# A change to a kernel

A Trainium2 kernel in raw Bass. Each change is traced through the code before it is run; then its result is given, and at the end why.

## The inputs

From the reference program:

~~~python
D_MODEL = 1024
BATCH = 1
SEQ = 512
DEPTH = 2
N_MIXERS = 2
CHUNK = 128
GMLP_WIDTH = D_MODEL
GMLP_GROUPS = 8
GMLP_GROUP_DIM = GMLP_WIDTH // GMLP_GROUPS
RWKV_HEAD = 64
RWKV_HEADS = D_MODEL // RWKV_HEAD
DECAY_LORA = 64
AAA_LORA = 64
MV_LORA = 32
GATE_LORA = 160
D_FF = 4 * D_MODEL
N_A = (DEPTH + 1) // 2
N_B = DEPTH // 2
N_VRES = max(N_B - 1, 0)
ALPHA = (2.0 * DEPTH) ** 0.25
BETA = (8.0 * DEPTH) ** -0.25
LN_EPS = 1e-5
GN_EPS = 64e-5
kernel_name = 'hybrid_gmlp_rwkv7_deepnorm_trunk'
~~~

The reference program's inputs, by name, type and shape:

~~~text
x: float32 [1, 512, 1024]
ln1_g: float32 [2, 1024]
ln1_b: float32 [2, 1024]
ln2_g: float32 [2, 1024]
ln2_b: float32 [2, 1024]
ffn_w1: float32 [2, 1024, 4096]
ffn_w2: float32 [2, 4096, 1024]
gm_w_in: float32 [1, 1024, 2048]
gm_vn_g: float32 [1, 1024]
gm_vn_b: float32 [1, 1024]
gm_ws: float32 [1, 8, 128, 128]
gm_bs: float32 [1, 8, 128]
gm_w_out: float32 [1, 1024, 1024]
rw_mu: float32 [1, 6, 1024]
rw_w_rkv: float32 [1, 3, 1024, 1024]
rw_w0: float32 [1, 1024]
rw_w1: float32 [1, 1024, 64]
rw_w2: float32 [1, 64, 1024]
rw_a0: float32 [1, 1024]
rw_a1: float32 [1, 1024, 64]
rw_a2: float32 [1, 64, 1024]
rw_g1: float32 [1, 1024, 160]
rw_g2: float32 [1, 160, 1024]
rw_k_k: float32 [1, 1024]
rw_k_a: float32 [1, 1024]
rw_r_k: float32 [1, 16, 64]
rw_gn_g: float32 [1, 1024]
rw_gn_b: float32 [1, 1024]
rw_w_o: float32 [1, 1024, 1024]
rw_v0: float32 [0, 1024]
rw_v1: float32 [0, 1024, 32]
rw_v2: float32 [0, 32, 1024]
~~~

## The kernel

This version passes the check below. Parts that the changes do not touch are left out, as marked.

~~~python
import math
from contextlib import ExitStack
import concourse.bass as bass
from concourse import mybir
P = 128
SLOTS = 4
LN_EPS = 1e-5
GN_EPS = 64e-5
BASE = 8
LEVELS = (8, 16, 32, 64)
ALU = mybir.AluOpType
ACT = mybir.ActivationFunctionType
# ... lines 13 to 17 left out
        self.sem, self.n = sem, 0
# ... lines 19 to 22 left out
class Step:
    def __init__(self, i, c):
        self.i, self.c, self.half = i, c, c % 2
        self.t = i + c // 2 if c >= 2 else i
    def nth(self, per_step, k):
        return self.i * (2 * per_step) + (self.c * per_step + k)
    def loaded(self):
        return self.i * 16 + (self.c // 2 + 1) * 16
def trunk(nc, x, ln1_g, ln1_b, ln2_g, ln2_b, ffn_w1, ffn_w2, gm_w_in, gm_vn_g, gm_vn_b, gm_ws, gm_bs,
          gm_w_out, rw_mu, rw_w_rkv, rw_w0, rw_w1, rw_w2, rw_a0, rw_a1, rw_a2, rw_g1, rw_g2, rw_k_k,
          rw_k_a, rw_r_k, rw_gn_g, rw_gn_b, rw_w_o, out):
    _, S, D = x.shape
    depth, _, FF = ffn_w1.shape
    GROUPS = gm_ws.shape[1]
    TT, KT, FT = S // P, D // P, FF // P
    ALPHA = (2.0 * depth) ** 0.25
    HALF = D // 2
    HEADS, N = rw_r_k.shape[1:]
    LORA, GLORA = rw_w1.shape[2], rw_g1.shape[2]
    HH = HEADS // 2
# ... lines 43 to 61 left out
    first_slab, first_act, at, act_at = {}, {}, 0, 0
    for name, kind, count, _ in stream:
        first_slab[name] = at
# ... lines 65 to 68 left out
    with ExitStack() as ctx:
        here = [(nc.sbuf_base + 31) // 32 * 32]
# ... lines 71 to 79 left out
        place = {}
        def sem(name):
            return ctx.enter_context(nc.semaphore(name))
        raw = sb("raw", [P, SLOTS, D])
        w_hi = sb("w_hi", [P, SLOTS, D], F32R)
        w_lo = sb("w_lo", [P, SLOTS, D], F32R)
        a_hi = sb("a_hi", [P, SLOTS, S], F32R)
        a_lo = sb("a_lo", [P, SLOTS, S], F32R)
        PAD = 8
        xT = sb("xT", [P, KT, PAD + S])
        x_tok = sb("x_tok", [P, TT, D])
        xT_hi = sb("xT_hi", [P, KT, S], F32R)
        xT_lo = sb("xT_lo", [P, KT, S], F32R)
# ... lines 93 to 106 left out
        cursor = [0, 0]
        def over(name, shape):
            size = 4
            for n in shape[1:]:
                size *= n
            where, cursor[0] = cursor[0], cursor[0] + (size + 31) // 32 * 32
            assert cursor[0] <= cursor[1], name
            return sb(name, shape, at=where)
        cursor[:] = place["big"] + (FT * S - 4 * D) * 4, place["gains"]
        k_k, k_a, r_k = (over(name, [P, D]) for name in ("k_k", "k_a", "r_k"))
# ... lines 117 to 120 left out
        keep_level = [over(f"keep_level{b}", [P, P]) for b in LEVELS]
# ... lines 122 to 140 left out
        early = over("early", [P, 2, 4, HALF])
        late = over("late", [P, 2, 2, HALF])
        SIG, AA, KK, RR = range(4)
        GG, VV = range(2)
        tok_ar = over("tok_ar", [P, 2, HALF])
# ... lines 146 to 166 stand in the diff
        gn = sb("gn", [P, 2, D], at=place["gains"])
        mu = sb("mu", [P, 6, KT])
        mu_rows = sb("mu_rows", [6 * KT, P])
        halves = sb("halves", [P, 2])
        select = sb("select", [P, BASE])
        decays = sb("decays", [P, 2, PAIRS, 2])
        small = sb("small", [P, 9, HH])
        SQ, NORM, RNORM, YSUM, YVAR, YSTD, YR, BONUS = range(8)
# ... lines 175 to 186 stand in the diff
        bank = [ctx.enter_context(nc.psum_tensor(f"bank{b}", [P, S], F32)) for b in range(8)]
        raw_in = [sem(f"raw_in{j}") for j in range(SLOTS)]
        w_hi_ready, w_lo_ready, slab_used = sem("w_hi_ready"), sem("w_lo_ready"), sem("slab_used")
        a_hi_ready, a_lo_ready = sem("a_hi_ready"), sem("a_lo_ready")
        tile_summed = sem("tile_summed")
        bank_read = sem("bank_read")
        squared = sem("squared")
        v_read = sem("v_read")
        x_in, gains_in, ws_arrived, bs_arrived = sem("x_in"), sem("gains_in"), sem("ws_arrived"), sem("bs_arrived")
        ident_ready, ws_masked, wsT_summed, wsT_ready = sem("ident_ready"), sem("ws_masked"), sem("wsT_summed"), sem("wsT_ready")
        x_turned, xT_ready, xT_split = sem("x_turned"), sem("xT_ready"), sem("xT_split")
# ... lines 198 to 202 left out
        lora_mixed, lora_used, lora_summed, low_ready = sem("lora_mixed"), sem("lora_used"), sem("lora_summed"), sem("low_ready")
        bank_projected, proj_read = sem("bank_projected"), sem("proj_read")
        stage_out = [sem("stage_out0"), sem("stage_out1")]
        x_mixed, ones_ready, masks_ready, state_zero = sem("x_mixed"), sem("ones_ready"), sem("masks_ready"), sem("state_zero")
        early_in, late_in = [sem("early_in0"), sem("early_in1")], [sem("late_in0"), sem("late_in1")]
        late_used = sem("late_used")
        cum_summed, lx_ready, exp_ready = sem("cum_summed"), sem("lx_ready"), sem("exp_ready")
        kk_scaled, kk_squared, ss_ready, norm_ready, k_ready = (
            sem("kk_scaled"), sem("kk_squared"), sem("ss_ready"), sem("norm_ready"), sem("k_ready"))
# ... lines 212 to 217 stand in the diff
        mu_in, mu_turned, mu_ready = sem("mu_in"), sem("mu_turned"), sem("mu_ready")
        y_summed, s_summed, state_ready = sem("y_summed"), sem("s_summed"), sem("state_ready")
        yc_ready, yq_ready, yvar_ready, ystd_ready, yr_ready, bonus_ready, y_done = (
            sem("yc_ready"), sem("yq_ready"), sem("yvar_ready"), sem("ystd_ready"), sem("yr_ready"),
            sem("bonus_ready"), sem("y_done"))
        prep_linked, end_linked, pool_linked, rk_scaled = (
            sem("prep_linked"), sem("end_linked"), sem("pool_linked"), sem("rk_scaled"))
        y_turned, yT_ready = sem("y_turned"), sem("yT_ready")
        STEPS = 2 * TT
# ... lines 227 to 234 left out
        def _(sp):
            sp.dma_start(x_tok[:], x[0].rearrange("(t p) n -> p t n", p=P)).then_inc(x_in, 16)
            def load(name, source, i, j):
                n0 = first_slab[name]
                if n0 + j >= SLOTS or not isinstance(i, int) or i > 0:
                    sp.wait_ge(w_lo_ready, i * SLOTS + (n0 + j - SLOTS + 1))
                dst = raw[:, j, :]
                if dict((s[0], s[1]) for s in stream)[name] == "columns":
                    dst = dst.rearrange("p (k c) -> p k c", c=P)
                sp.dma_start(dst, source(i * SLOTS + j)).then_inc(raw_in[j], 16)
            def load_early(t, half):
                sp.dma_start(early[:, half, :, :],
                             proj[0:4, t, :, half * HALF:(half + 1) * HALF].rearrange("u p n -> p u n")
                             ).then_inc(early_in[half], 16)
            def load_late(t, half):
                sp.dma_start(late[:, half, :, :],
                             proj[4:6, t, :, half * HALF:(half + 1) * HALF].rearrange("u p n -> p u n")
                             ).then_inc(late_in[half], 16)
            for name, _, count, source in stream:
# ... lines 254 to 260 stand in the diff
                                load_early(0, 1)
                                for z in range(2):
# ... lines 263 to 265 left out
                                with sp.Fori(1, TT) as t:
                                    for half in range(2):
                                        sp.wait_ge(bonus_ready, t * 2 + (half - 1))
# ... lines 269 to 281 left out
        def _(pool):
# ... lines 283 to 301 left out
            def then(instruction):
                pool.wait_ge(pool_done, done.inc(instruction))
            def keep(out, compare, pattern, base, by_partition):
                then(nc.gpsimd.affine_select(out=out, in_=out, compare_op=compare, fill=0.0, base=base,
                                             pattern=pattern, channel_multiplier=by_partition))
            then(nc.gpsimd.memset(keep_before[:], 1.0))
            keep(keep_before[:, 0, :], ALU.is_gt, [[1, P]], 0, -1)
            keep(keep_before[:, 1, :], ALU.is_ge, [[1, P]], 0, -1)
            then(nc.gpsimd.memset(keep_block[:], 1.0))
            blocks = keep_block[:].rearrange("p (m c) -> p m c", c=BASE)
            keep(blocks, ALU.is_ge, [[-BASE, P // BASE], [0, BASE]], 0, 1)
# ... lines 313 to 322 stand in the diff
            keep(cumulate[MID:P, :], ALU.is_ge, [[1, P]], -MID, -1)
            then(nc.gpsimd.memset(halves[:], 0.0))
            then(nc.gpsimd.memset(halves[0:MID, 0:1], DECAY))
            nc.gpsimd.memset(halves[MID:P, 1:2], DECAY).then_inc(masks_ready, 1)
            pool.wait_ge(masks_ready, 1)
# ... lines 328 to 333 stand in the diff
                pool.wait_ge(k_ready, n.nth(1, 1))
                nc.gpsimd.tensor_tensor(rk[:], early[:, half, RR, :], early[:, half, KK, :], ALU.mult
                                        ).then_inc(rk_scaled, 1)
                pool.wait_ge(rk_scaled, n.nth(1, 1))
                nc.gpsimd.tensor_tensor(rk[:], rk[:], r_k[:, col], ALU.mult).then_inc(rk_ready, 1)
            def finish(s):
                half, col = s.half, slice(s.half * HALF, (s.half + 1) * HALF)
                def link(k, instruction):
                    instruction.then_inc(pool_linked, 1)
                    pool.wait_ge(pool_linked, s.nth(5, k))
                def heads(ap):
                    return ap.rearrange("p (h n) -> p h n", n=N)
# ... lines 346 to 352 stand in the diff
                link(2, nc.gpsimd.tensor_tensor(heads(yc[:]), heads(yc[:]), per_head(YR), ALU.mult))
                link(3, nc.gpsimd.tensor_tensor(yc[:], yc[:], gn[:, 0, col], ALU.mult))
                link(4, nc.gpsimd.tensor_tensor(yc[:], yc[:], gn[:, 1, col], ALU.add))
                link(5, nc.gpsimd.tensor_tensor(yc[:], yc[:], bonus_v[:], ALU.add))
# ... lines 357 to 366 stand in the diff
            low_groups(first_slab["rw_out"] // SLOTS, SLABS // SLOTS)
        @block.scalar
        def _(act):
# ... lines 370 to 380 left out
            def round_weights(i, j, n0):
                n0, j = n0 + j // SLOTS * SLOTS, j % SLOTS
                act.wait_ge(raw_in[j], i * 16 + 16 * (n0 // SLOTS + 1))
                if not isinstance(i, int) or n0 + i * SLOTS >= SLOTS:
                    act.wait_ge(slab_used, i * SLOTS + (n0 + j - SLOTS + 1))
                nc.scalar.activation(w_hi[:, j, :], raw[:, j, :], ACT.Copy).then_inc(w_hi_ready, 1)
            AHEAD = 2
            def ahead(i, j, n0):
                if isinstance(i, int) and n0 + i * SLOTS + j + AHEAD >= SLABS:
                    return
                round_weights(i, j + AHEAD, n0)
            def row_product(name, count, source, wait_source=None):
                n0 = first_slab[name]
                def group(i, aheads):
                    for j in range(SLOTS):
                        if j < aheads:
                            ahead(i, j, n0)
                        if wait_source is not None:
                            wait_source(i * SLOTS + j)
                        nc.scalar.activation(a_hi[:, j, :], source(i * SLOTS + j), ACT.Copy).then_inc(a_hi_ready, 1)
                if count == KT:
                    group(0, SLOTS)
                else:
                    with act.Fori(0, count // SLOTS - 1) as i:
                        group(i, SLOTS)
                group(count // SLOTS - 1, AHEAD)
# ... lines 407 to 432 stand in the diff
            for t in range(TT):
                turned(0, t)
            for h in range(2):
                act.wait_ge(wsT_summed, h + 1)
                nc.scalar.activation(wsT[:, 4 * h:4 * h + 4, :], bank[6 + h][:].rearrange("p (g t) -> p g t", t=P),
                                     ACT.Copy).then_inc(wsT_ready, 1)
# ... lines 439 to 452 left out
            for f in range(KT):
                n0 = first_slab["u"]
                ahead(f // SLOTS, f % SLOTS, n0)
                if f in (1, 2, 3, 4):
                    std_of(0, f - 1)
                act.wait_ge(slab_used, n0 + f + 1)
# ... lines 459 to 465 stand in the diff
                                    (lg1[:], rw_g1[0].rearrange("(k p) n -> p k n", p=P)),
                                    (lw2[0:LORA, :], rw_w2[0]), (lw2[LORA:LORA + 1, :], rw_w0),
                                    (la2[0:LORA, :], rw_a2[0]), (la2[LORA:LORA + 1, :], rw_a0),
                                    (lg2[:], rw_g2[0, 0:P]), (lg2b[:], rw_g2[0, P:GLORA])):
                    nc.scalar.dma_start(dst, source).then_inc(lora_in, 16)
            def mlp(layer, up_before, loads_between=False):
                n0 = first_slab[f"up{layer}"]
                def up_body(i, j):
                    ahead(i, j, n0)
                    act.wait_ge(slab_used, i * SLOTS + (n0 + j + 1))
                    if layer or not (isinstance(i, int) and i == 0 and j < 2):
                        act.wait_ge(squared, i * SLOTS + (FT * layer + j + 1))
                    nc.scalar.activation(relu[:, j % 2, :], bank[j][:], ACT.Relu).then_inc(bank_read, 1)
                with act.Fori(0, FT // SLOTS) as i:
                    for j in range(SLOTS):
                        up_body(i, j)
                act.wait_ge(squared, FT * (layer + 1) + 2)
                if loads_between:
                    load_small()
                row_product(f"down{layer}", FT, lambda k: big[:, k, :])
            load_gains(2, ln2_g[0:1], ln2_b[0:1])
            mlp(0, KT, loads_between=True)
# ... lines 488 to 525 left out
            for u, name in enumerate(products):
                n0 = first_slab[name]
# ... lines 528 to 544 left out
            def decays_of(n):
                act.wait_ge(lx_ready, n.nth(1, 1))
                nc.scalar.activation(decays[:, n.half], bank[5][:, 0:2 * PAIRS].rearrange("p (a b) -> p a b", b=2),
                                     ACT.Exp).then_inc(exp_ready, 1)
                nc.scalar.activation(p_prev[:], p_prev[:], ACT.Exp).then_inc(exp_ready, 1)
                nc.scalar.activation(p_inv[:], bank[4][:], ACT.Exp, scale=-1.0).then_inc(exp_ready, 1)
                nc.scalar.activation(p_mid[:], bank[4][:], ACT.Exp).then_inc(exp_ready, 1)
# ... lines 552 to 563 left out
            def iteration(q, s, n):
# ... lines 565 to 568 left out
                for z in range(STAGES):
                    if z in ON_ACT:
                        for g in range(2):
                            act.wait_ge(inv_summed, q.nth(2 * STAGES, 2 * z + g + 1))
                            nc.scalar.activation(inverse[q.half][z][3][:, 4 * g:4 * g + 4, :],
                                                 bank[2 * (z % 2) + g][:].rearrange("p (h t) -> p h t", t=P), ACT.Copy
                                                 ).then_inc(inv_copied, 1)
                    if s and z == 0:
                        copy_x(s)
# ... lines 578 to 588 stand in the diff
            decays_of(Step(0, 0))
# ... lines 590 to 597 left out
            act.wait_ge(late_used, STEPS)
            next_weights("value", KT)
            load_gains(3, ln1_g[1:2], ln1_b[1:2])
            for t in range(TT):
                for h in range(2):
                    act.wait_ge(y_turned, 2 * t + h + 1)
                    nc.scalar.activation(yT[:, 4 * h:4 * h + 4, t * P:(t + 1) * P],
                                         bank[2 * t + h][:].rearrange("p (k t) -> p k t", t=P), ACT.Copy
# ... lines 606 to 612 stand in the diff
        @block.vector
        def _(dve):
            done = Tally(dve_done)
            def then(instruction):
                dve.wait_ge(dve_done, done.inc(instruction))
# ... lines 618 to 647 left out
            def residual_norm(name, which, times, split=True):
                dve.wait_ge(gains_in, 32 * (which + 2))
                product = [s[0] for s in stream if s[1] == "rows"].index(name)
                for t in range(TT):
                    if t < TT - 1:
                        dve.wait_ge(tile_summed, product * (TT - 1) + t + 1)
                    else:
                        dve.wait_ge(slab_used, first_slab[name] + dict((s[0], s[2]) for s in stream)[name])
                    for h in range(2):
                        y = x_tok[:, t, h * HALF:(h + 1) * HALF]
                        last = done.inc(nc.vector.scalar_tensor_tensor(y, y, ALPHA, bank[2 * t + h][:],
                                                                       ALU.mult, ALU.add))
# ... lines 660 to 676 stand in the diff
            dve.wait_ge(gains_in, 32)
# ... lines 678 to 691 left out
            groups(KT, lambda i, j: low_of(i, j, first_act["gm_out"], lambda k: gatedT[:, k, :]))
            residual_norm("gm_out", 0, 1)
            def mlp(layer, up_before):
                def square(i, j):
                    dve.wait_ge(bank_read, i * SLOTS + (up_before + j + 1))
                    nc.vector.tensor_tensor(big[:, i * SLOTS + j, :], relu[:, j % 2, :], relu[:, j % 2, :],
                                            ALU.mult).then_inc(squared, 1)
                groups(FT, square)
                groups(FT, lambda i, j: low_of(i, j, first_act[f"down{layer}"], lambda k: big[:, k, :]))
# ... lines 701 to 733 left out
            def per_head(k):
# ... lines 735 to 741 stand in the diff
            def scale_kk(n):
                dve.wait_ge(early_in[n.half], n.loaded())
                nc.vector.tensor_tensor(kkn[:], early[:, n.half, KK, :], k_k[:, n.half * HALF:(n.half + 1) * HALF],
                                        ALU.mult).then_inc(kk_scaled, 1)
            def sum_kk(n):
                dve.wait_ge(kk_squared, n.nth(1, 1))
                nc.vector.tensor_reduce(small[:, SQ, :], by_head(scratch[:]), AX.X, ALU.add).then_inc(ss_ready, 1)
            def decay_before(n):
                dve.wait_ge(cum_summed, n.nth(1, 1))
                nc.vector.scalar_tensor_tensor(p_prev[:], early[:, n.half, SIG, :], -DECAY, bank[4][:],
                                               ALU.mult, ALU.add).then_inc(lx_ready, 1)
            def normalise_kk(n):
                dve.wait_ge(norm_ready, n.nth(1, 1))
# ... lines 755 to 769 stand in the diff
                nc.vector.tensor_tensor(tok_ar[:, A_, :], kkn[:], p_prev[:], ALU.mult).then_inc(tok_ready, 1)
                dve.wait_ge(exp_ready, n.nth(4, 3))
# ... lines 772 to 777 stand in the diff
            def sum_bonus(n):
                dve.wait_ge(rk_ready, n.nth(1, 1))
                nc.vector.tensor_reduce(small[:, BONUS + n.half, :], by_head(rk[:]), AX.X, ALU.add
                                        ).then_inc(bonus_ready, 1)
# ... lines 782 to 787 left out
            def state_behind(s):
                dve.wait_ge(s_summed, s.nth(1, 1))
                for e in range(2):
                    rows_, cols_ = slice(e * N, (e + 1) * N), slice(e * N, (e + 1) * N)
                    now = state[rows_, s.half, :, cols_]
# ... lines 793 to 798 left out
            def centre_y(s):
                dve.wait_ge(y_summed, s.nth(1, 1))
                end_link(s, 3, nc.vector.tensor_reduce(small[:, YSUM, :], by_head(bank[7][:]), AX.X, ALU.add))
                end_link(s, 4, nc.vector.tensor_scalar(small[:, YSUM, :], small[:, YSUM, :], 1.0 / N, None, ALU.mult))
                nc.vector.tensor_tensor(by_head(yc[:]), by_head(bank[7][:]), per_head(YSUM), ALU.subtract
                                        ).then_inc(yc_ready, 1)
# ... lines 805 to 812 left out
            def four_heads(mask):
                return mask[:].unsqueeze(1).broadcast_to([P, 4, P])
            def iteration(q, s, n):
# ... lines 816 to 823 left out
                def link(k, instruction):
                    instruction.then_inc(base_linked, 1)
                    dve.wait_ge(base_linked, q.nth(4 + 2 * (BASE - 1), k))
                for g in range(2):
                    four = slice(4 * g, 4 * g + 4)
# ... lines 829 to 848 left out
                for g in range(2):
                    four = slice(4 * g, 4 * g + 4)
                    nc.vector.tensor_tensor(
                        inv_t[:, q.half, four, :].rearrange("p h (m c) -> p h m c", c=BASE),
                        block_inv[:, four, :].unsqueeze(2).broadcast_to([P, 4, P // BASE, BASE]),
                        keep_block[:].rearrange("p (m c) -> p m c", c=BASE).unsqueeze(1).broadcast_to([P, 4, P // BASE, BASE]),
                        ALU.mult).then_inc(base_ready, 1)
                if s:
# ... lines 857 to 894 stand in the diff
            dve.wait_ge(slab_used, first_slab["rw_out"])
            then(nc.vector.memset(state[:], 0.0))
            then(nc.vector.memset(start[:], 0.0))
            then(nc.vector.tensor_reduce(select[:], ident[:].rearrange("p (m j) -> p j m", j=BASE), AX.X, ALU.add))
            for c in range(BASE):
                here = select[:, c:c + 1].broadcast_to([P, HH])
# ... lines 901 to 912 left out
            groups(KT, lambda i, j: low_of(i, j, first_act["rw_out"], lambda k: yT[:, k, :]))
# ... lines 914 to 917 left out
        def _(pe):
# ... lines 919 to 921 left out
            def row_tile(j, t, start, stop):
                tok = slice(t * P, (t + 1) * P)
                for a, ws in ((a_hi, (w_hi, w_lo)), (a_lo, (w_hi,))):
                    for w in ws:
                        for h in range(2):
                            last = nc.tensor.matmul(bank[2 * t + h][:], a[:, j, tok], w[:, j, h * HALF:(h + 1) * HALF],
# ... lines 928 to 934 stand in the diff
                    pe.wait_ge(w_lo_ready, i * SLOTS + (n0 + j + 1))
                    pe.wait_ge(a_hi_ready, i * SLOTS + (m0 + j + 1))
                    pe.wait_ge(a_lo_ready, i * SLOTS + (m0 + j + 1))
                def group(i, start):
                    for j in range(SLOTS):
                        arrived(i, j)
                        for t in range(TT):
                            if start and j == 0 and bank_free is not None:
                                bank_free(t)
                            last = row_tile(j, t, start and j == 0, False)
                        last.then_inc(slab_used, 1)
                group(0, True)
                if count > 2 * SLOTS:
                    with pe.Fori(1, count // SLOTS - 1) as i:
                        group(i, False)
                for t in range(TT):
                    for j in range(SLOTS):
                        if t == 0:
                            arrived(count // SLOTS - 1, j)
# ... lines 954 to 976 stand in the diff
                for h in range(2):
                    for k in range(4):
                        last = nc.tensor.transpose(bank[2 * t + h][:, k * P:(k + 1) * P],
                                                   x_tok[:, t, (4 * h + k) * P:(4 * h + k + 1) * P], ident[:])
                    last.then_inc(x_turned, 1)
# ... lines 982 to 986 left out
            for h in range(2):
                pe.wait_ge(xT_ready, 7 + h)
# ... lines 989 to 991 left out
            pe.wait_ge(xT_ready, 2 * TT)
            pe.wait_ge(mu_in, 16)
            nc.tensor.transpose(bank[5][:, 0:6 * KT], mu_rows[:], ident[0:6 * KT, 0:6 * KT]).then_inc(mu_turned, 1)
# ... lines 995 to 1001 stand in the diff
                else:
                    pe.wait_ge(bank_read, f - 3)
                column_slab(f // SLOTS, f % SLOTS, first_slab["u"])
            pe.wait_ge(v_ready, TT)
            for g in range(GROUPS):
# ... lines 1007 to 1010 left out
                                            wsT[:, g, :], start=True, stop=True)
# ... lines 1012 to 1030 stand in the diff
                for m, products in enumerate((((0, lw1[:, k, :]),), ((1, la1[:, k, :]),),
                                              ((2, lg1[:, k, 0:P]), (3, lg1[:, k, P:GLORA])))):
# ... lines 1033 to 1131 left out
            def iteration(q, s, n):
                interactions(q)
                for z, (what, left, right, _, _, next_to_last) in enumerate(inverse[q.half]):
                    for g in range(2):
                        if z == 0:
# ... lines 1137 to 1142 stand in the diff
                            evacuated(q, z - 2, g)
                        elif s:
                            pe.wait_ge(inv_added, q.nth(2 * len(ON_DVE), 0))
                        for h in range(4 * g, 4 * g + 4):
                            dst = bank[2 * (z % 2) + g][:, (h % 4) * P:(h % 4 + 1) * P]
# ... lines 1148 to 1175 left out
            for t in range(TT):
                pe.wait_ge(late_used, 2 * t + 2)
                for h in range(2):
                    for k in range(4):
                        last = nc.tensor.transpose(bank[2 * t + h][:, k * P:(k + 1) * P],
# ... lines 1181 to 1188 stand in the diff
def kernel(**inputs):
    import numpy as np
# ... lines 1191 to 1202 left out
~~~

## The check

Each version is built for the chip and then run in the instruction-level simulator with its race detector on. The run must end, and the outputs must be finite and agree with the reference within bounds. A version can fail by a data race, a semaphore race, a deadlock, NaN or inf, wrong values, a read of memory that it has not written, or a refusal by the build. The simulator fills memory that was never written with NaN and refuses most reads of bytes that still belong to an earlier tile. The race detector takes semaphore waits and drains, with what follows from them, as order. Queue order serves between TensorE's matmuls and transposes, except in the row-tile case below; on another engine it does not order a compute instruction's write after an earlier compute instruction's read, whatever the distance. It also counts as data races, when nothing orders them, two engines on one PSUM bank and 32-partition quadrant, reads included; two matmuls from different row tiles of one tiling mode into one bank and quadrant; and two Pool instructions in which different Q7 cores both read or both write the same 16 partitions, the cores being counted from each operand's start partition. A wait on an engine's compute instruction covers its earlier compute instructions. Most reads of SBUF or PSUM bytes last written under another tensor's name are refused, padding included.

## Change 1, to the kernel above

~~~diff
--- before.py
+++ after.py
@@ -146,21 +146,23 @@
         tok_bk = over("tok_bk", [P, 2, 2, HALF])
         A_, R_, B_, K_ = range(4)
         turned4 = over("turned4", [P, 2, PAIRS, 4, P])
-        kkn, p_mid, p_inv, p_prev, scratch, rk = (over(name, [P, HALF]) for name in
-                                                  ("kkn", "p_mid", "p_inv", "p_prev", "scratch", "rk"))
+        kkn, p_mid, p_inv, p_prev, scratch, k_gain = (over(name, [P, HALF]) for name in
+                                                  ("kkn", "p_mid", "p_inv", "p_prev", "scratch", "k_gain"))
         gram_t = over("gram_t", [P, HH, P])
         in_block = over("in_block", [P, HH, P])
         left_inv = over("left_inv", [P, HH, P])
         block_n = over("block_n", [P, HH, BASE])
         spread = over("spread", [P, BASE, HH, BASE])
-        cursor[:] = place["raw"] + 2 * D * 4, place["x_tok"]
+        cursor[:] = place["raw"] + D * 4, place["x_tok"]
         gram = over("gram", [P, 2, HH, 4, P])
         B_A, B_R, K_A, K_R = range(4)
         inv_t = over("inv_t", [P, 2, HH, P])
         inv = over("inv", [P, HH, P])
+        level_n = [over("level_n", [P, HH, P]), in_block]
         block_inv = over("block_inv", [P, HH, BASE])
         terms = over("terms", [P, HH, BASE, BASE])
         xs, us, yc, bonus_v = (over(name, [P, HALF]) for name in ("xs", "us", "yc", "bonus_v"))
+        rk = bonus_v
         start = over("start", [P, PAIRS, P])
         y_tok = over("y_tok", [P, TT, D])
         yT = sb("yT", [P, KT, S], at=place["big"])
@@ -175,12 +177,13 @@
         def inverse_of(half):
             growing = inv_t[:, half]
             stages = [("turn", gram[:, half, :, B_A, :], None, gram_t, "act", False)]
-            for _ in LEVELS:
-                stages += [("mask", gram_t, growing, left_inv, "dve", True), ("turn", growing, None, inv, "act", False),
+            for level in range(len(LEVELS)):
+                stages += [("left", level_n[level % 2], growing, left_inv, "act", True), ("turn", growing, None, inv, "act", False),
                            ("add", inv, left_inv, growing, "dve", True)]
             return stages
         inverse = [inverse_of(half) for half in range(2)]
         STAGES = len(inverse[0])
+        LEFT = [1 + 3 * level for level in range(len(LEVELS))]
         ON_ACT = [s for s in range(STAGES) if inverse[0][s][4] == "act"]
         ON_DVE = [s for s in range(STAGES) if inverse[0][s][4] == "dve"]
         proj = nc.dram_tensor("proj", (6, TT, P, D), F32, kind="Internal").ap()
@@ -212,6 +215,7 @@
         tok_ready, rk_ready, turned_summed, turned_ready = sem("tok_ready"), sem("rk_ready"), sem("turned_summed"), sem("turned_ready")
         gram_summed, gram_ready, base_ready = sem("gram_summed"), sem("gram_ready"), sem("base_ready")
         spread_ready, replicated, base_linked = sem("spread_ready"), sem("replicated"), sem("base_linked")
+        level_ready, k_linked = sem("level_ready"), sem("k_linked")
         inv_summed, inv_copied, inv_added = sem("inv_summed"), sem("inv_copied"), sem("inv_added")
         start_ready, x_summed, xs_ready, u_summed, us_ready = (
             sem("start_ready"), sem("x_summed"), sem("xs_ready"), sem("u_summed"), sem("us_ready"))
@@ -254,7 +258,7 @@
                 if count == KT:
                     for i in range(count // SLOTS):
                         for j in range(SLOTS):
-                            if (name, i, j) == ("rw_out", 0, 2):
+                            if (name, i, j) == ("rw_out", 0, 1):
                                 for z in range(2):
                                     sp.wait_ge(stage_out[z], 16 * 5 * TT // 2)
                                 load_early(0, 0)
@@ -313,10 +317,10 @@
             keep(blocks, ALU.is_ge, [[BASE, P // BASE], [0, BASE]], BASE - 1, -1)
             for b, level in zip(LEVELS, keep_level):
                 then(nc.gpsimd.memset(level[:], 0.0))
-                odd = level[:].rearrange("p (m e c) -> p m e c", e=2, c=b)[:, :, 1, :]
-                then(nc.gpsimd.memset(odd, 1.0))
-                keep(odd, ALU.is_ge, [[-2 * b, P // (2 * b)], [0, b]], 0, 1)
-                keep(odd, ALU.is_ge, [[2 * b, P // (2 * b)], [0, b]], b - 1, -1)
+                even = level[:].rearrange("p (m e c) -> p m e c", e=2, c=b)[:, :, 0, :]
+                then(nc.gpsimd.memset(even, 1.0))
+                keep(even, ALU.is_ge, [[-2 * b, P // (2 * b)], [0, b]], -b, 1)
+                keep(even, ALU.is_ge, [[2 * b, P // (2 * b)], [0, b]], 2 * b - 1, -1)
             then(nc.gpsimd.memset(cumulate[0:MID, :], -DECAY))
             then(nc.gpsimd.memset(cumulate[MID:P, :], DECAY))
             keep(cumulate[0:MID, :], ALU.is_gt, [[-1, P]], 0, 1)
@@ -328,6 +332,29 @@
             low_groups(first_slab["key"] // SLOTS, first_slab["rw_out"] // SLOTS)
             pool.wait_ge(gn_in, 32)
             pool.wait_ge(rw_in, 48)
+            def level_of(q, level):
+                if level == 0:
+                    pool.wait_ge(base_linked, q.nth(4 + 2 * (BASE - 1), 4))
+                for g in range(2):
+                    four = slice(4 * g, 4 * g + 4)
+                    if level == 0:
+                        pool.wait_ge(inv_copied, q.nth(2 * len(ON_ACT), g + 1))
+                    elif level >= 2:
+                        pool.wait_ge(inv_summed, q.nth(2 * STAGES, 2 * LEFT[level - 2] + g + 1))
+                    nc.gpsimd.tensor_tensor(level_n[level % 2][:, four, :], gram_t[:, four, :],
+                                            keep_level[level][:].unsqueeze(1).broadcast_to([P, 4, P]), ALU.mult
+                                            ).then_inc(level_ready, 1)
+            def scale_k(n):
+                now, gain = early[:, n.half], k_a[:, n.half * HALF:(n.half + 1) * HALF]
+                def link(k, instruction):
+                    instruction.then_inc(k_linked, 1)
+                    pool.wait_ge(k_linked, n.nth(3, k))
+                pool.wait_ge(early_in[n.half], n.loaded())
+                link(1, nc.gpsimd.tensor_tensor(k_gain[:], now[:, AA, :], gain, ALU.mult))
+                link(2, nc.gpsimd.tensor_tensor(k_gain[:], k_gain[:], gain, ALU.subtract))
+                pool.wait_ge(kk_scaled, n.nth(1, 1))
+                link(3, nc.gpsimd.tensor_tensor(k_gain[:], k_gain[:], now[:, KK, :], ALU.mult))
+                nc.gpsimd.tensor_tensor(now[:, KK, :], now[:, KK, :], k_gain[:], ALU.add).then_inc(k_ready, 1)
             def bonus_terms(n):
                 half, col = n.half, slice(n.half * HALF, (n.half + 1) * HALF)
                 pool.wait_ge(early_in[half], n.loaded())
@@ -346,7 +373,7 @@
                 def per_head(k):
                     return small[:, k, :].unsqueeze(2).broadcast_to([P, HH, N])
                 pool.wait_ge(late_in[half], s.loaded())
-                pool.wait_ge(bonus_ready, s.nth(1, 1))
+                pool.wait_ge(bonus_ready, s.nth(1, 2 if s.c < STEPS - 1 else 1))
                 link(1, nc.gpsimd.tensor_tensor(heads(bonus_v[:]), heads(late[:, half, VV, :]),
                                                 per_head(BONUS + half), ALU.mult))
                 pool.wait_ge(yr_ready, s.nth(1, 1))
@@ -357,10 +384,19 @@
                 nc.gpsimd.tensor_tensor(y_tok[:, s.t, col], yc[:], late[:, half, GG, :], ALU.mult
                                         ).then_inc(late_used, 1)
             def iteration(q, s, n):
+                level_of(q, 0)
+                level_of(q, 1)
+                if n:
+                    scale_k(n)
+                level_of(q, 2)
+                level_of(q, 3)
                 if s:
                     finish(s)
                 if n:
                     bonus_terms(n)
+            pool.wait_ge(a_lo_ready, first_act["value"] + KT)
+            scale_k(Step(0, 0))
+            pool.wait_ge(slab_used, first_slab["rw_out"])
             bonus_terms(Step(0, 0))
             steps(pool, iteration)
             finish(Step(0, STEPS - 1))
@@ -407,26 +443,28 @@
             def next_weights(name, count):
                 for j in range(AHEAD, SLOTS):
                     ahead(count // SLOTS - 1, j, first_slab[name])
-            def turned(times, t):
+            def turned(times, t, rounded=False):
                 for h in range(2):
                     b = 2 * t + h
                     act.wait_ge(x_turned, times * 2 * TT + b + 1)
-                    nc.scalar.activation(xT[:, 4 * h:4 * h + 4, PAD + t * P:PAD + (t + 1) * P],
-                                         bank[b][:].rearrange("p (k t) -> p k t", t=P), ACT.Copy
+                    dst = (xT_hi[:, 4 * h:4 * h + 4, t * P:(t + 1) * P] if rounded
+                           else xT[:, 4 * h:4 * h + 4, PAD + t * P:PAD + (t + 1) * P])
+                    nc.scalar.activation(dst, bank[b][:].rearrange("p (k t) -> p k t", t=P), ACT.Copy
                                          ).then_inc(xT_ready, 1)
             def std_of(norm, t):
                 act.wait_ge(var_ready, norm * TT + t + 1)
                 nc.scalar.activation(std[:], mean_var[:, 1:2], ACT.Sqrt).then_inc(std_ready, 1)
-            def finish_norm(name, count, norm, times):
+            def finish_norm(name, count, norm, times, rounded=False):
                 for t in range(TT):
                     if t == TT - 1:
                         next_weights(name, count)
                     std_of(norm, t)
                     if times is not None and t == 2:
-                        turned(times, 0)
+                        turned(times, 0, rounded)
+                        turned(times, 1, rounded)
                 if times is not None:
-                    for t in range(1, TT):
-                        turned(times, t)
+                    for t in range(2, TT):
+                        turned(times, t, rounded)
             load_gains(0, gm_vn_g, gm_vn_b)
             round_weights(0, 0, 0)
             round_weights(0, 1, 0)
@@ -459,7 +497,7 @@
                 nc.scalar.activation(uT[:, f, :], bank[f % SLOTS][:], ACT.Gelu).then_inc(bank_read, 1)
             load_gains(1, ln1_g[0:1], ln1_b[0:1])
             row_product("gm_out", KT, lambda k: gatedT[:, k, :], lambda k: act.wait_ge(gated, 2 * k + 2))
-            finish_norm("gm_out", KT, 1, 1)
+            finish_norm("gm_out", KT, 1, 1, True)
             def load_small():
                 for dst, source in ((lw1[:], rw_w1[0].rearrange("(k p) n -> p k n", p=P)),
                                     (la1[:], rw_a1[0].rearrange("(k p) n -> p k n", p=P)),
@@ -578,11 +616,11 @@
                         copy_u(s)
                     if n and z == 0:
                         square_kk(n)
-                    if n and z == 2:
-                        decays_of(n)
-                    if s and z == 5:
+                    if s and z == 2:
                         square_y(s)
                     if n and z == 5:
+                        decays_of(n)
+                    if n and z == 8:
                         norm_of(n)
                     if s and z == 8:
                         std_y(s)
@@ -606,7 +644,7 @@
                                          ).then_inc(yT_ready, 1)
             act.wait_ge(yT_ready, 2 * TT)
             row_product("rw_out", KT, lambda k: yT[:, k, :])
-            finish_norm("rw_out", KT, 3, 3)
+            finish_norm("rw_out", KT, 3, 3, True)
             load_gains(4, ln2_g[1:2], ln2_b[1:2])
             mlp(1, KT + FT)
             finish_norm("down1", FT, 4, None)
@@ -660,17 +698,28 @@
                     dve.wait_ge(dve_done, last)
                     normalise(x_tok[:, t, :], (which + 1) * TT + t, x_ready)
                     if t == 2 and times is not None and split:
-                        split_x(0, times)
+                        low_x(0, times)
+                        low_x(1, times)
                 if times is not None and split:
-                    for t in range(1, TT):
-                        split_x(t, times)
+                    for t in range(2, TT):
+                        low_x(t, times)
+            def low_x(t, times):
+                for h in range(2):
+                    k = slice(4 * h, 4 * h + 4)
+                    dve.wait_ge(xT_ready, times * 2 * TT + 2 * t + h + 1)
+                    nc.vector.tensor_tensor(xT_lo[:, k, t * P:(t + 1) * P],
+                                            bank[2 * t + h][:].rearrange("p (k t) -> p k t", t=P),
+                                            xT_hi[:, k, t * P:(t + 1) * P].bitcast(F32), ALU.subtract
+                                            ).then_inc(xT_split, 1)
             def split_x(t, times):
                 dve.wait_ge(xT_ready, times * 2 * TT + 2 * (t + 1))
                 here = slice(t * P, (t + 1) * P)
                 src = xT[:, :, PAD + t * P:PAD + (t + 1) * P]
                 then(nc.vector.tensor_copy(xT_hi[:, :, here], src))
-                nc.vector.tensor_tensor(xT_lo[:, :, here], src, xT_hi[:, :, here].bitcast(F32), ALU.subtract
-                                        ).then_inc(xT_split, 1)
+                for h in range(2):
+                    k = slice(4 * h, 4 * h + 4)
+                    nc.vector.tensor_tensor(xT_lo[:, k, here], src[:, k, :], xT_hi[:, k, here].bitcast(F32),
+                                            ALU.subtract).then_inc(xT_split, 1)
             for t in range(TT):
                 split_x(t, 0)
             groups(KT, lambda i, j: low_of(i, j, first_act["v"], lambda k: xT[:, k, PAD:]))
@@ -735,7 +784,7 @@
                 return small[:, k, :].unsqueeze(2).broadcast_to([P, HH, N])
             def prep_link(n, k, instruction):
                 instruction.then_inc(prep_linked, 1)
-                dve.wait_ge(prep_linked, n.nth(5, k))
+                dve.wait_ge(prep_linked, n.nth(4, k))
             def end_link(s, k, instruction):
                 instruction.then_inc(end_linked, 1)
                 dve.wait_ge(end_linked, s.nth(5, k))
@@ -755,15 +804,8 @@
                 prep_link(n, 1, nc.vector.tensor_scalar(small[:, NORM, :], small[:, NORM, :], 1e-12, None, ALU.max))
                 prep_link(n, 2, nc.vector.reciprocal(small[:, RNORM, :], small[:, NORM, :]))
                 prep_link(n, 3, nc.vector.tensor_tensor(by_head(kkn[:]), by_head(kkn[:]), per_head(RNORM), ALU.mult))
-            def scale_k(n):
-                now = early[:, n.half]
-                prep_link(n, 4, nc.vector.scalar_tensor_tensor(scratch[:], now[:, AA, :], -1.0,
-                                                               k_a[:, n.half * HALF:(n.half + 1) * HALF],
-                                                               ALU.add, ALU.mult))
-                nc.vector.scalar_tensor_tensor(now[:, KK, :], scratch[:], 1.0, now[:, KK, :],
-                                               ALU.add, ALU.mult).then_inc(k_ready, 1)
-                dve.wait_ge(k_ready, n.nth(1, 1))
-                prep_link(n, 5, nc.vector.scalar_tensor_tensor(scratch[:], kkn[:], -1.0, now[:, AA, :],
+            def scale_b(n):
+                prep_link(n, 4, nc.vector.scalar_tensor_tensor(scratch[:], kkn[:], -1.0, early[:, n.half, AA, :],
                                                                ALU.mult, ALU.mult))
             def decay_ab(n):
                 dve.wait_ge(exp_ready, n.nth(4, 2))
@@ -772,6 +814,8 @@
                 nc.vector.tensor_tensor(tok_bk[:, n.half, 0, :], scratch[:], p_inv[:], ALU.mult).then_inc(tok_ready, 1)
             def decay_kr(n):
                 now = early[:, n.half]
+                dve.wait_ge(k_ready, n.nth(1, 1))
+                dve.wait_ge(exp_ready, n.nth(4, 3))
                 nc.vector.tensor_tensor(tok_bk[:, n.half, 1, :], now[:, KK, :], p_inv[:], ALU.mult).then_inc(tok_ready, 1)
                 dve.wait_ge(exp_ready, n.nth(4, 4))
                 nc.vector.tensor_tensor(tok_ar[:, R_, :], now[:, RR, :], p_mid[:], ALU.mult).then_inc(tok_ready, 1)
@@ -857,38 +901,35 @@
                     state_behind(s)
                 if n:
                     decay_before(n)
+                if s:
+                    centre_y(s)
+                if n:
+                    sum_kk(n)
                 for g in range(2):
                     dve.wait_ge(base_ready, q.nth(2, g + 1))
                 for z in ON_DVE:
-                    what, _, _, result, _, _ = inverse[q.half][z]
+                    result = inverse[q.half][z][3]
                     for g in range(2):
                         dve.wait_ge(inv_summed, q.nth(2 * STAGES, 2 * z + g + 1))
                         four = slice(4 * g, 4 * g + 4)
                         product = bank[2 * (z % 2) + g][:].rearrange("p (h t) -> p h t", t=P)
-                        other = four_heads(keep_level[(z - 1) // 3]) if what == "mask" else result[:, four, :]
-                        nc.vector.tensor_tensor(result[:, four, :], product, other,
-                                                ALU.mult if what == "mask" else ALU.add).then_inc(inv_added, 1)
-                    if s and z == 1:
-                        centre_y(s)
-                    if n and z == 3:
-                        sum_kk(n)
-                    if s and z == 6:
+                        nc.vector.tensor_tensor(result[:, four, :], product, result[:, four, :], ALU.add
+                                                ).then_inc(inv_added, 1)
+                    if s and z == 3:
                         variance_y(s)
                     if n and z == 6:
+                        decay_kr(n)
+                    if n and z == 9:
                         normalise_kk(n)
-                    if n and z == 7:
-                        scale_k(n)
+                        scale_b(n)
+                        decay_ab(n)
                     if s and z == 9:
                         rstd_y(s)
-                    if n and z == 9:
-                        decay_ab(n)
-                    if n and z == 10:
-                        decay_kr(n)
             first_step, last_step = Step(0, 0), Step(0, STEPS - 1)
             scale_kk(first_step)
             sum_kk(first_step)
             normalise_kk(first_step)
-            scale_k(first_step)
+            scale_b(first_step)
             decay_before(first_step)
             decay_ab(first_step)
             decay_kr(first_step)
@@ -928,7 +969,7 @@
                                                     start=start and a is a_hi and w is w_hi,
                                                     stop=stop and a is a_lo)
                 return last
-            def row_product(name, count, turning=None, bank_free=None):
+            def row_product(name, count, turning=None, bank_free=None, split_turns=False):
                 n0, m0 = first_slab[name], first_act[name]
                 def arrived(i, j):
                     pe.wait_ge(w_hi_ready, i * SLOTS + (n0 + j + 1))
@@ -954,23 +995,27 @@
                         last = row_tile(j, t, False, j == SLOTS - 1)
                         if t == TT - 1:
                             last.then_inc(slab_used, 1)
+                            if turning is not None and j == 1:
+                                turn_x(turning, 1)
                     if t < TT - 1:
                         last.then_inc(tile_summed, 1)
-                    if turning is not None and t >= 2:
-                        turn_x(turning, t - 2)
-                if turning is not None:
+                    if turning is not None and t == 2:
+                        turn_x(turning, 0)
+                if turning is not None and not split_turns:
                     for t in range(2, TT):
                         turn_x(turning, t)
-            def column_slab(i, j, n0):
+            def column_slab(i, j, n0, tokens=slice(0, S), used=True):
                 pe.wait_ge(w_hi_ready, i * SLOTS + (n0 + j + 1))
                 pe.wait_ge(w_lo_ready, i * SLOTS + (n0 + j + 1))
                 for k in range(KT):
                     col = slice(k * P, (k + 1) * P)
-                    nc.tensor.matmul(bank[j][:], w_hi[:, j, col], xT_hi[:, k, :], start=k == 0, stop=False)
-                    nc.tensor.matmul(bank[j][:], w_hi[:, j, col], xT_lo[:, k, :], start=False, stop=False)
-                    last = nc.tensor.matmul(bank[j][:], w_lo[:, j, col], xT_hi[:, k, :], start=False,
+                    dst = bank[j][:, tokens]
+                    nc.tensor.matmul(dst, w_hi[:, j, col], xT_hi[:, k, tokens], start=k == 0, stop=False)
+                    nc.tensor.matmul(dst, w_hi[:, j, col], xT_lo[:, k, tokens], start=False, stop=False)
+                    last = nc.tensor.matmul(dst, w_lo[:, j, col], xT_hi[:, k, tokens], start=False,
                                             stop=k == KT - 1)
-                last.then_inc(slab_used, 1)
+                if used:
+                    last.then_inc(slab_used, 1)
             def turn_x(norms, t):
                 if norms is not None:
                     pe.wait_ge(x_ready, norms * TT + t + 1)
@@ -995,7 +1040,7 @@
             pe.wait_ge(wsT_ready, 2)
             pe.wait_ge(mu_ready, 1)
             row_product("v", KT)
-            pe.wait_ge(xT_split, TT)
+            pe.wait_ge(xT_split, 2 * TT)
             for f in range(KT):
                 if f < 4:
                     pe.wait_ge(v_read, f + 1)
@@ -1012,19 +1057,24 @@
                 last.then_inc(mixed, 1)
             pe.wait_ge(bank_read, KT)
             pe.wait_ge(gated, 2 * GROUPS)
-            row_product("gm_out", KT, 0)
-            def mlp(layer, splits, up_before, turning):
+            row_product("gm_out", KT, 0, split_turns=True)
+            def mlp(layer, norms, splits, up_before, turning):
                 n0 = first_slab[f"up{layer}"]
-                pe.wait_ge(xT_split, splits)
+                pe.wait_ge(xT_split, splits + TT)
                 for f in range(SLOTS):
-                    column_slab(0, f, n0)
+                    column_slab(0, f, n0, slice(0, 2 * P), False)
+                    if f >= 2:
+                        turn_x(norms, f)
+                pe.wait_ge(xT_split, splits + 2 * TT)
+                for f in range(SLOTS):
+                    column_slab(0, f, n0, slice(2 * P, S))
                 with pe.Fori(1, FT // SLOTS) as i:
                     for j in range(SLOTS):
                         pe.wait_ge(bank_read, i * SLOTS + (up_before + j - SLOTS + 1))
                         column_slab(i, j, n0)
                 pe.wait_ge(bank_read, up_before + FT)
                 row_product(f"down{layer}", FT, turning)
-            mlp(0, 2 * TT, KT, 1)
+            mlp(0, 0, 2 * TT, KT, 1)
             pe.wait_ge(xT_ready, 3 * 2 * TT)
             pe.wait_ge(lora_in, 16 * 9)
             for k in range(KT):
@@ -1137,6 +1187,8 @@
                             pe.wait_ge(gram_ready, q.nth(HH, 4 * g + 4))
                         elif z == 1:
                             pe.wait_ge(base_ready, q.nth(2, 2))
+                        if z in LEFT:
+                            pe.wait_ge(level_ready, q.nth(2 * len(LEVELS), 2 * LEFT.index(z) + g + 1))
                         if next_to_last:
                             evacuated(q, z - 1, g)
                         if z >= 2:
@@ -1181,8 +1233,8 @@
                                                    y_tok[:, t, (4 * h + k) * P:(4 * h + k + 1) * P], ident[:])
                     last.then_inc(y_turned, 1)
             pe.wait_ge(yT_ready, 2 * TT)
-            row_product("rw_out", KT, 2)
-            mlp(1, 3 * TT, KT + FT, None)
+            row_product("rw_out", KT, 2, split_turns=True)
+            mlp(1, 2, 4 * TT, KT + FT, None)
 _INS = ["x", "ln1_g", "ln1_b", "ln2_g", "ln2_b", "ffn_w1", "ffn_w2", "gm_w_in", "gm_vn_g", "gm_vn_b", "gm_ws",
         "gm_bs", "gm_w_out", "rw_mu", "rw_w_rkv", "rw_w0", "rw_w1", "rw_w2", "rw_a0", "rw_a1", "rw_a2", "rw_g1",
         "rw_g2", "rw_k_k", "rw_k_a", "rw_r_k", "rw_gn_g", "rw_gn_b", "rw_w_o"]
~~~

### Trace

1. The hunks, in order.
 - Buffers: `rk` becomes an alias of `bonus_v`. `k_gain` takes the old place of `rk`. `gram` starts at `raw` slot 1, and `level_n` is new, its second half being `in_block`.
 - `inverse_of`: the "mask" stage becomes a "left" stage copied by ScalarE. `LEFT` = 1, 4, 7, 10.
 - Semaphores `level_ready` and `k_linked` are new.
 - SP: the early load moves to slab ("rw_out", 0, 1).
 - Pool: the masks are flipped; `level_of` and `scale_k` are added; the `bonus_ready` wait in `finish` changes.
 - ScalarE: `turned` may write `xT_hi`; `finish_norm` is reordered; `decays_of`, `square_y` and `norm_of` change stage.
 - VectorE: `low_x` is added, `split_x` increments twice per tile, `scale_k` goes, `scale_b` and `decay_kr` move.
 - TensorE: `turn_x` calls move; `column_slab` gains `tokens` and `used`; `mlp` runs its first four slabs in two passes; `level_ready` is waited on.

2. Space after `cursor[:] = place["raw"] + D * 4`. In bytes: 4096 offset, gram 32768, inv_t 8192, inv 4096, level_n 4096, block_inv 256, terms 2048, four halves 8192, start 2048, y_tok 16384. The sum is 82176. If `raw`, `w_hi`, `w_lo`, `a_hi`, `a_lo` and `xT` lie in the printed order, the limit is 3·16384 + 2·8192 + 16640 = 82176. It fits exactly: the old offset was 4096 larger and had no level_n.

3. Is the flipped mask the right one? The old mask kept even-block rows and odd-block columns of gram·growing. Now the transposed gram is masked before the product, so odd rows and even columns must stay. `[[-2 * b, ...]], -b, 1` keeps p ≥ 2bm + b, and the other line keeps p ≤ 2bm + 2b − 1. Since growing is block diagonal at that level, both orders give the same product.

4. Is `gram_t` masked before it is filled, or refilled too soon? ON_ACT has nine stages (0,1,2,4,5,7,8,10,11). Pool's level 0 waits `inv_copied` at 18 per step plus g + 1, which is stage 0. Stage 10 on TensorE waits the eighth `level_ready`, so the next step's copy into `gram_t` follows Pool's last read. Level 2 rewrites level_n[0] after `inv_summed` of stage 1. The reads of `in_block` behind `base_linked` 4 are in left-out lines.

5. Does `rk = bonus_v` lose data? `finish(s)` overwrites the product of q, and `s.nth(1, 2 ...)` waits until the sums through q exist: for s = 0 that is 2. The last finish waits STEPS. This closes on the alias.

6. `scale_k` forms AA·k_a − k_a, times KK, plus KK, the same value as before. Each step is chained through `k_linked`, the third waits `kk_scaled`, and `decay_kr` waits `k_ready`.

7. `low_x` subtracts `xT_hi` from a PSUM bank, one PSUM input, after `xT_ready` of that same half, so ScalarE's read of the bank is finished. The counts: 8 from the first split, which matches `pe.wait_ge(xT_split, 2 * TT)`. gm_out then adds 8; mlp 0 waits 12 and later 16. Twelve means tiles 0 and 1, whose banks 0 to 3 are the ones the first pass writes. A second `start` in those banks clears bits, not data, as the Trainium skill's PSUM page states, so the finished left halves survive.

8. gm_out's tail: does ScalarE block TensorE there? At t = 2 `turned(times, 1, rounded)` waits for transposes that TensorE issues at t = 3 after j == 1. TensorE's `x_ready` for tile 1 needs only `std_of(1, 1)`, already done, and VectorE's normalisation of tile 1. The weights of gm_out's slabs 6 and 7 were rounded by `group(count // SLOTS - 1, AHEAD)`. No cycle so far.

9. Next, the weights for the first pass of `mlp(0, 0, 2 * TT, KT, 1)`. Let n0 be the first slab of up0. ScalarE alone increments `w_hi_ready`, in `round_weights`. How many up0 slabs are rounded before `finish_norm` ends? `next_weights` runs `for j in range(AHEAD, SLOTS)`, j = 2 and 3, calling `round_weights(1, 4, ...)` and `round_weights(1, 5, ...)`. With gm_out's eight slabs these are up0 slabs 0 and 1. So `w_hi_ready` stands at n0 + 2.

10. Where is slab 2 rounded? In `up_body(i, j)` with i = 0, j = 0: `ahead(i, j, n0)` rounds slab 2. That body is reached only after `finish_norm("gm_out", KT, 1, 1, True)` has returned, with only the gain load (its body is left out; its calls pass gains, not slabs) between.

11. What does `finish_norm` wait for at its end? `for t in range(2, TT): turned(times, t, rounded)`, and `turned` waits `x_turned` at times·8 + b + 1. For t = 2, h = 0 that is 8 + 4 + 1 = 13. The first pass through x gave 8; `turn_x` for tiles 0 and 1 in gm_out brings it to 12.

12. Who gives 13? `row_product("gm_out", KT, 0, split_turns=True)` skips the final turns of tiles 2 and 3. They now stand in `mlp`:
 `column_slab(0, f, n0, slice(0, 2 * P), False)` then `if f >= 2: turn_x(norms, f)`.
 f = 0 needs n0 + 1 and f = 1 needs n0 + 2, both present. f = 2 first runs `pe.wait_ge(w_hi_ready, i * SLOTS + (n0 + j + 1))`, that is n0 + 3. Only after this slab would `turn_x(norms, 2)` raise `x_turned`.

13. Does that close into a cycle? TensorE waits for slab 2's rounding. ScalarE rounds slab 2 only after `turned(1, 2)`. That waits for the transposes TensorE has behind slab 2. Each engine takes its stream in order and no other printed line increments either semaphore. The cycle is complete on every schedule.

14. Would the first pass end even without the turns? f = 3 needs n0 + 4. Slab 3 is rounded in `up_body(0, 1)`, after `up_body(0, 0)` has waited `slab_used` at n0 + 1. With `used` False the first pass gives no `slab_used`; the first increment is in the second pass, after f = 3 of the first. That is a second cycle, independent of the first. Layer 1 has the same form.

15. The moved RWKV stages, briefly. `copy_u`, `square_kk` and `square_y` stand at z = 0 and 2, and the TensorE work behind them is early. `decays_of` at z = 5 precedes `decay_kr` at z = 6, and `norm_of` at z = 8 precedes `normalise_kk` at z = 9. The order of the `tok_ready` increments changes, and its waits are in left-out lines. All of this lies after mlp 0.

16. Weighing: the buffer and mask changes hold where visible. The first fault met is certain and needs no timing: in mlp 0, TensorE stops at `w_hi_ready` n0 + 3 while ScalarE stops at `x_turned` 13. The forecast is a deadlock.

Verdict before the run: it deadlocks (chance of passing: 3 in 100).

### Result

The version deadlocked.

~~~text
DeadlockException: Deadlock detected!
simulate(): machine quiescent with 14 timeline(s) still parked — deadlock:
  Core 0: ACT waits for PE, PE waits for ACT.
  The program has branches, so an instruction said to be still to come may never run.
  Core 0: ACT is stuck at I-1103 (Activation, kernel.py:452): x_turned (Sem121) is 12 and must be >= 13. PE I-4567 (Matmult, kernel.py:1024) would add 1, but comes 28 instructions after I-4538, where PE is stuck; 19 more instructions would add to it.
  Core 0: PE is stuck at I-45
~~~

## Trying a fix

Steps 9 to 13 already found this: ACT waits for `x_turned` 13 against 12, PE holds the transposes. The cut message hides PE's own wait. Step 14's second cycle is also real. Limiting the early pass to the two rounded slabs, in the shared `mlp`, cures both layers.

~~~diff
--- before.py
+++ after.py
@@ -1062,11 +1062,10 @@
                 n0 = first_slab[f"up{layer}"]
                 pe.wait_ge(xT_split, splits + TT)
-                for f in range(SLOTS):
+                for f in range(2):
                     column_slab(0, f, n0, slice(0, 2 * P), False)
-                    if f >= 2:
-                        turn_x(norms, f)
+                    turn_x(norms, f + 2)
                 pe.wait_ge(xT_split, splits + 2 * TT)
                 for f in range(SLOTS):
-                    column_slab(0, f, n0, slice(2 * P, S))
+                    column_slab(0, f, n0, slice(2 * P if f < 2 else 0, S))
                 with pe.Fori(1, FT // SLOTS) as i:
                     for j in range(SLOTS):
~~~

Slabs 0 and 1 are rounded before `turned(1, 2)`, so both turns get through. The second pass then gives `slab_used` for slab 0, which frees `up_body(0, 0)` and the rounding of slab 3. Slabs 2 and 3 take all tokens in one pass, and each slab still counts once. The risk is a second fault in the moved RWKV stages, likely in `scratch` or the `tok_ready` order, whose waits stand in left-out lines. Chance of passing: 77 in 100.

The patched version passed the check.

The run confirms that both layers' turns get through and that the forecast's risk in `scratch` and the `tok_ready` order, a guess at left-out lines, did not show; the patched version was not run on a chip. The patch cures both cycles. It gives up the early pass over tiles 0 and 1 for slabs 2 and 3, which now start behind both turns and the full `xT_split` wait.

## Why change 1 failed

The deciding rule comes from the code: each engine meets its own waits in program order, and here neither wait can be met first. Before the change, `row_product` issued every turn before any up slab, and `column_slab` gave `slab_used` after each slab, so rounding slabs 2 and 3 as late as `up_body` was harmless. A chip would hang too.

The trace in hindsight. Steps 9 to 13 decided it, and they hold.

Step 14's second cycle is real in the code, but no run shows it alone. The patched version lacks it, since the early pass stops after slab 1 and the second pass raises `slab_used` for slab 0 before it asks for slab 3.

Step 15 leans on left-out bodies of `copy_u`, `square_kk`, `square_y` and `norm_of`. The pass settles, for the simulator, the doubts left in steps 4 and 15 (`in_block`, the order of `tok_ready`), since the patch leaves those lines alone.

To carry over. When work that one engine waits for is moved behind another engine's later slabs, count how many slabs are already prepared at that point and where the next is prepared. When a pass stops signalling slabs as used, check which preparations waited on that signal.
